# A change to a kernel

A Trainium2 kernel in raw Bass. Each change is traced through the code before it is run; then its result is given, and at the end why.

## The inputs

From the reference program:

~~~python
D_MODEL = 1024
BATCH = 1
SEQ = 1024
DEPTH = 1
N_MIXERS = 2
N_HYENA_LAYERS = (DEPTH + N_MIXERS - 1) // N_MIXERS
N_NA_LAYERS = DEPTH // N_MIXERS
GRID_W = 64
RMS_EPS = 1e-6
HY_SHORT_CONV = 3
HY_EMB_DIM = 33
HY_N_BANDS = (HY_EMB_DIM - 1) // 2
HY_FILTER_WIDTH = 64
HY_FAST_DECAY_PCT = 0.3
HY_SLOW_DECAY_PCT = 1.5
HY_DECAY_TARGET = 1e-2
NA_HEADS = 16
NA_HEAD_DIM = D_MODEL // NA_HEADS
NA_KH = 8
NA_KW = 16
FFN_HIDDEN = -(-8 * D_MODEL // (3 * 256)) * 256
CTX_LEN = 256
GLA_HEADS = 4
GLA_DK = 128
GLA_DV = 256
GLA_KW = GLA_HEADS * GLA_DK
GLA_VW = GLA_HEADS * GLA_DV
GATE_RANK = 16
GATE_NORM = 16.0
CHUNK = 64
ROPE_BASE = 10000.0
POOL_WINDOWS = (2, 4, 8, 16)
POOL_GROUPS = 4
POOL_W = D_MODEL
POOL_GW = POOL_W // POOL_GROUPS
EPS = 1e-6
IN_SPLITS = (GLA_KW, GLA_KW, GLA_VW, GLA_VW, GATE_RANK, GATE_RANK, POOL_W, POOL_W, D_MODEL, D_MODEL)
D_IN = 2 * GLA_KW + 2 * GLA_VW + 2 * GATE_RANK + 2 * POOL_W + 2 * D_MODEL
_drawn_inputs = setup_inputs
def setup_inputs(seed=0):
    out = dict(first_inputs(seed))
    for name, value in second_inputs(seed + 1).items():
        if name != "x":
            out[name + "_2"] = value
    return out
def setup_inputs(seed=0):
    import zlib
    import numpy as np
    out = dict(_drawn_inputs(seed))
    spreads = {}
    factors = {'norm_mix': 2.866,
     'norm_ffn': 10.955,
     'norm_final': 7.892,
     'hy_b_in': 3.208,
     'hy_conv_b': 3.071,
     'hy_f_b1': 8.0,
     'hy_f_b2': 8.0,
     'hy_f_b3': 8.0,
     'hy_f_freq': 8.0,
     'hy_decay': 3.054,
     'b_mod_2': 4.713,
     'hy_b_out': 8.0,
     'ctx_2': 3.375,
     'gla_norm_g_2': 5.334,
     'pool_scale_2': 5.01}
    for name, (base, spread) in spreads.items():
        noise = np.random.default_rng([zlib.crc32(name.encode()), seed]).standard_normal(out[name].shape)
        drawn = base * np.exp(spread * noise) if base else spread * noise
        out[name] = __import__('jax').numpy.asarray(drawn.astype(out[name].dtype))
    for name, factor in factors.items():
        out[name] = (out[name] * factor).astype(out[name].dtype)
    return out
~~~

## The kernel

This version passes the check below. Parts that the changes do not touch are left out, as marked.

~~~python
from contextlib import ExitStack
import numpy as np
import concourse.bass as bass
from concourse import mybir
F32 = mybir.dt.float32
F32R = mybir.dt.float32r
ACT = mybir.ActivationFunctionType
ALU = mybir.AluOpType
ds = bass.ds
P = 128
D = 1024
T = 1024
KT = D // P
# ... lines 14 to 29 left out
PAD = 8
# ... lines 31 to 59 left out
PAIRS = N2 // 2
# ... lines 61 to 69 left out
ZPANELS = range(4, 16)
def tap_values_of(n):
    return range(2 * (n - 6), 2 * (n - 5)) if 6 <= n < 14 else ()
# ... lines 73 to 75 left out
for _n in ZPANELS:
    ZTAP += [("panel", _n)] + [("value", _m) for _m in tap_values_of(_n)] + [("spread", _m) for _m in tap_spreads_of(_n)]
def ztap_aux(*job):
    return len([j for j in ZTAP[:ZTAP.index(job)] if j[0] != "panel"]) + 1
PHASES = [("mlp0", 1, 0), ("zin0", 1, 1), ("zin1", 1, 1), ("norm1", 1, 0), ("zin2", 1, 1), ("mlp1", 1, 0),
          ("zin3", 1, 1), ("mlp2", 1, 0), ("ztap", len(ZTAP), len(ZPANELS)), ("sfwd", len(SFWD), X0_SFWD),
          ("spec", 0, 0), ("inv", len(INV), 0), ("wout", 8, 8), ("first", 1, 1), ("norm2", 1, 0), ("second", 3, 3)]
# ... lines 83 to 94 left out
def item(kind, j, i=0):
    return RING.index((kind, j, i))
Q_JUMP = item("f", S_END - 1)
# ... lines 98 to 110 left out
TS = T // 2
J0, N0, A0 = {}, {}, {}
# ... lines 113 to 122 left out
assert N0["wout"] % 2 == 0
# ... lines 124 to 136 left out
    def wait(self, but=0):
        self.eng.wait_ge(self.sem, self.base + (self.n - but))
    def link(self, ins):
        self.do(ins)
        self.wait()
# ... lines 142 to 146 left out
def program(nc, d, out):
    ctx = ExitStack()
    with ctx:
# ... lines 150 to 161 left out
        RA = RH + 65536
        RX = RA + 65536
        RT = RX + 32768
        assert o_small + 568 <= o_raw and RT + 18880 <= nc.sbuf_usable_end
        K = 1024
# ... lines 167 to 179 left out
        H = at("H", [P, 2, KT, T], RH, F32R)
# ... lines 181 to 194 left out
        Hf = H[:, :, :, :].bitcast(F32)
        T2h = at("T2h", [P, 2, 4, TS], RA, F32R)
        T2t = at("T2t", [P, 2, 4, TS], RA)
        T3h = at("T3h", [P, 2, 4, TS], RA + 32 * K, F32R)
        T3t = at("T3t", [P, 2, 4, TS], RA + 32 * K)
        T4h = [at("T4hi", [P, 4, TS], RA + 24 * K, F32R), at("T4lo", [P, 4, TS], RA + 56 * K, F32R)]
        T4t = at("T4t", [P, 4, TS], RA + 56 * K)
        S1w, S2w = (at(f"S{x + 1}w", [P, 4, P], RT + 4 * K + 2 * K * x) for x in range(2))
# ... lines 203 to 212 left out
        S = at("S", [P, KT, T], RA)
# ... lines 214 to 284 left out
        act_chain, dve_chain = sem("act_chain"), sem("dve_chain")
# ... lines 286 to 309 left out
        class NormSems:
            def __init__(self, tag, chain=True, split=True, tiles=True):
# ... lines 312 to 316 left out
                if split:
                    self.hi, self.lo = sem(f"hi_{tag}"), sem(f"lo_{tag}")
        n1, n2 = NormSems("mix", tiles=False), NormSems("ffn", tiles=False)
        n3, ncx, n4 = NormSems("x2"), NormSems("ctx"), NormSems("fin2", split=False)
        nf1 = NormSems("fin", chain=False, split=False)
# ... lines 322 to 334 left out
        gr_in = [(filt_in, 208), (sem("gr_in1"), 0), (sem("gr_in2"), 0)]
        bs_in = [(sem("bs_in"), 0), (s1_out[0], 16 * (N2 // 4)), (s1_out[1], 16 * (N2 // 4))]
        kf_in = [(x_in[1 + u], 16) for u in range(3)] + [(g1_out[u], 16 * (N2 // 2 + N2 // 4)) for u in range(2)]
        def landed(ring, g):
            s, b = ring[g % len(ring)]
            return s, b + 16 * (g // len(ring) + 1)
        y_out = [sem(f"y_out{u}") for u in range(3)]
        y_late = sem("y_late")
        Y_HALVES = range(GROUPS - 2, GROUPS)
        def y_stored(g):
            return y_out[g % 3], 16 * (g // 3 + 1)
        def y_rows(g):
            b = 64 * (g % 2) + 32 * (g // 8) + g // 2 % 4
            return slice(b, b + 29, 4)
        skip_made, y_made, y_hi, y_lo = sem("skip_made"), sem("y_made"), sem("y_hi"), sem("y_lo")
        xr_in = sem("xr_in")
        gx_hi, gx_lo, gx0 = n2.hi, n2.lo, KT
        lrt_made, shift_made = n1.r0, n1.var
        R3 = ROT[1]
        shift_lr = cv[:, 0:1]
        sg_made, ff_prod, ff_hi, ff_lo = (sem(x) for x in ("sg_made", "ff_prod", "ff_hi", "ff_lo"))
        q_hi, q_lo, q_done, q_sum = (arg_made, 3), (tabs_made, N2), (decay_made, N2), (hb_made, 1)
        v1_made, u_made, d_out = (tap_sum, N2), (c_made, 24), (s_made, KT)
        t_sum, t_hi, t_lo = (skip_made, KT), (y_made, KT), (sn_made, PAIRS)
        t1_sum, t1_lo = (y_hi, KT), (y_lo, KT)
        gate_part, silu_part = (n1.sq, KT), (n1.acc, KT + 2)
# ... lines 361 to 367 stand in the diff
            kind, j, i = RING[m]
            if kind == "d":
                return quarter(wraw, i)
            return {0: quarter(wraw, 0), 2: quarter(wraw, 3), 5: quarter(wraw, 1)}[i]
        def panel_of(kind, j):
            return N0[f"{kind}{j}"]
        def raw_landed(n):
            return raw_in[n % 2], 16 * (n // 2 + 1)
        def d_done(j, o):
            if ("d", j, 0) in RING:
                return past(q_done, item("d", j, o // 2) + 1) if o % 2 else past(d_out, D_OUTS[j] + o // 2 + 1)
            if o % 4 == 3:
                return panel_done, N0[f"d{j}"] + o // 4 + 1
            return past(d_out, D_OUTS[j] + o - o // 4 + 1)
        def a_tile(f):
            return 4 + f % 2 if f < S_END else f - S_END
        def gate_panel(f):
            return ("first", 0) if f == 0 else ("second", 1) if f == 1 else (f"f{f}", 0)
        def up_panel(f):
            return ("second", 0) if f == 0 else ("second", 2) if f == 1 else (f"f{f}", 1)
        x_spilled, rot_in, cx_in = sem("x_spilled"), sem("rot_in"), sem("cx_in")
        gate_abs, gate_ln, wup_in = sem("gate_abs"), sem("gate_ln"), sem("wup_in")
        dif_made, exp_made, qk_made = sem("dif_made"), sem("exp_made"), sem("qk_made")
        key_hi_used = sin_made
        kdc_made, colexp = sem("kdc_made"), sem("colexp")
        state_made, sco_made = sem("state_made"), sem("sco_made")
# ... lines 394 to 424 left out
        def heads_pe(pe, h, free, panel_mm, first=False):
# ... lines 426 to 444 left out
            for k in range(KT + lag):
                if k < KT:
# ... lines 447 to 449 left out
                    last = panel_mm(p(3), n0 % 2, H, T, 8, (n3.lo, 0) if first else None, part=range(k, k + 1))
# ... lines 451 to 558 left out
        def heads_act(act, h, ch, first=False, last=False):
# ... lines 560 to 672 left out
        def heads_dve(dve, h, ch, first=False, last=False):
# ... lines 674 to 687 left out
            ch.link(V_.tensor_tensor(TT[1][:, :], TT[1][:, :], TT[0][:, :], ALU.subtract))
# ... lines 689 to 694 left out
            ch.link(V_.tensor_tensor(TT[3][:, :], TT[3][:, :], TT[2][:, :], ALU.subtract))
# ... lines 696 to 698 left out
            ch.link(V_.tensor_tensor(TT[3][:, :], TT[3][:, :], TT[2][:, :], ALU.subtract))
# ... lines 700 to 708 left out
            ch.link(V_.tensor_tensor(BBC[:, :, :], BBC[:, :, :], KDC[:, :, :], ALU.subtract))
# ... lines 710 to 715 left out
            ch.link(V_.tensor_tensor(BBC[:, 1, :], BBC[:, 1, :], KDC[:, 1, :], ALU.subtract))
# ... lines 717 to 719 left out
            for dr, t in ((0, TT[0]), (1, TT[3])):
                ch.link(V_.tensor_tensor(by_chunk(t[:, :]), by_chunk(BB[dr][:, :]), at_col(BB[dr][:, :], mids[dr]),
                                         ALU.subtract))
                V_.tensor_scalar(t[:, :], t[:, :], CLAMP, -CLAMP, ALU.min, ALU.max).then_inc(dif_made, 1)
            for dr in range(2):
                ch.do(V_.tensor_tensor(by_chunk(KDC[:, dr, :]), by_chunk(BBC[:, dr, :]), at_col(BBC[:, dr, :], mids[dr]),
                                       ALU.subtract))
            ch.wait()
            V_.tensor_scalar(KDC[:, :, :], KDC[:, :, :], CLAMP, -CLAMP, ALU.min, ALU.max).then_inc(dif_made, 1)
            for dr in range(2):
                ch.do(V_.tensor_tensor(dcol[dr][:, 0:8], BB[dr][:, ends[dr]::CH], BB[dr][:, mids[dr]::CH], ALU.subtract))
                i_ = V_.tensor_tensor(dcol[dr][:, 8:10], BBC[:, dr, ends[dr]::CH], BBC[:, dr, mids[dr]::CH], ALU.subtract)
# ... lines 732 to 811 left out
            if last:
                for q in range(2):
# ... lines 814 to 816 left out
                    V_.tensor_tensor(A[:, 1, O_ORDER[q], :], TT[q][:, :], A[:, 0, O_ORDER[q], :].bitcast(F32),
                                     ALU.subtract).then_inc(za_lo, 1)
# ... lines 819 to 833 left out
        def _(sp):
# ... lines 835 to 850 left out
            def panels(lo, hi):
                assert lo >= 2 and (hi - lo) % 2 == 0
                with sp.Fori(0, (hi - lo) // 2) as i:
                    for u in range(2):
                        n = lo + u + i * 2
                        sp.wait_ge(split_made, n - 1)
                        panel(n, (lo + u) % 2)
# ... lines 858 to 864 left out
            sp.wait_ge(n1.lo, KT)
# ... lines 866 to 902 left out
            for n in ZPANELS:
# ... lines 904 to 916 left out
            for m in range(N2):
# ... lines 918 to 924 left out
                if m == 11:
# ... lines 926 to 931 left out
                    sp.wait_ge(split_made, N0["wout"])
# ... lines 933 to 942 left out
            sp.wait_ge(panel_done, N0["wout"])
# ... lines 944 to 950 left out
            n = N0["wout"]
# ... lines 952 to 959 left out
            panels(N0["wout"] + 2, N0["second"] + 1)
# ... lines 961 to 980 left out
            def split_panels(lo, hi):
                for n in range(lo, hi):
# ... lines 983 to 991 left out
            sp.wait_ge(n2.lo, KT)
            for a in range(2):
                sp.dma_start(b12[:, a, :, :], Hf[:, a, 0:4, TS:T]).then_inc(b12_moved, 16)
            n = N0[f"f{S_FIRST}"]
            split_panels(N0["f2"], n + 2)
            def ring_panel(n, kind, j, i):
                sp.wait_ge(*past(q_lo, item(kind, j, i) + 1))
# ... lines 999 to 1077 left out
        def _(pool):
# ... lines 1079 to 1081 left out
            nc.gpsimd.tensor_tensor(wlo[:, 0, :, :], wraw[:, 0, :, :], whi[:, 0, :, :].bitcast(F32), ALU.subtract
                                    ).then_inc(split_made, 1)
            pool.wait_ge(split_made, 2)
            def pair(i, quick=False):
                for s in range(2):
# ... lines 1087 to 1092 left out
                    nc.gpsimd.tensor_tensor(wlo[:, s, :, :], wraw[:, s, :, :], whi[:, s, :, :].bitcast(F32),
                                            ALU.subtract).then_inc(split_made, 1)
            def rest(pairs_lo, pairs_hi):
                with pool.Fori(pairs_lo, pairs_hi) as i:
                    pair(i)
            rest(1, N0["wout"] // 2)
# ... lines 1099 to 1108 left out
            sub, add = ALU.subtract, ALU.add
            tt = nc.gpsimd.tensor_tensor
            def split(n):
                s = n % 2
                pool.wait_ge(*raw_landed(n))
                pool.wait_ge(panel_done, n - 1)
                nc.gpsimd.tensor_copy(whi[:, s, :, :], wraw[:, s, :, :]).then_inc(hi_made, 1)
                pool.wait_ge(hi_made, n + 1)
                tt(wlo[:, s, :, :], wraw[:, s, :, :], whi[:, s, :, :].bitcast(F32), sub).then_inc(split_made, 1)
            n_sum = 0
            def sum_(out, a, b, op):
                nonlocal n_sum
                tt(out, a, b, op).then_inc(t_sum[0], 1)
                n_sum += 1
                return n_sum
            def summed(n):
                pool.wait_ge(*past(t_sum, n))
            def moving_sums(k):
                sum_(T3t[:, 1, k, :], Hf[:, 0, k, TS:T], Hf[:, 1, k, TS:T], add)
                n = sum_(T3t[:, 0, k, :], Hf[:, 0, k + 4, TS:T], Hf[:, 1, k + 4, TS:T], add)
                sum_(T2t[:, 1, k, :], Hf[:, 0, k, 0:TS], Hf[:, 1, k, 0:TS], add)
                summed(n)
                n = sum_(T3t[:, 1, k, :], T3t[:, 0, k, :], T3t[:, 1, k, :], sub)
                sum_(T4t[:, k, :], Hf[:, 0, k + 4, 0:TS], Hf[:, 1, k + 4, 0:TS], add)
                summed(n)
                n = sum_(T2t[:, 1, k, :], T2t[:, 1, k, :], T3t[:, 1, k, :], add)
                summed(n)
                return sum_(T4t[:, k, :], T4t[:, k, :], T2t[:, 1, k, :], sub)
            def moving_low(k):
                for q, (lo, hi) in enumerate(((T3h[:, 1, k, :], T3h[:, 0, k, :]), (T2h[:, 1, k, :], T2h[:, 0, k, :]),
                                              (T4h[1][:, k, :], T4h[0][:, k, :]))):
                    pool.wait_ge(*past(t_hi, 3 * T_ORDER.index(k) + q + 1))
                    src = (T3t[:, 1, k, :], T2t[:, 1, k, :], T4t[:, k, :])[q]
                    tt(lo, src, hi.bitcast(F32), sub).then_inc(t_lo[0], 1)
            def first_sums(k):
                n = sum_(Ht[:, 1, k, TS:T], Hf[:, 0, k, TS:T], Hf[:, 1, k, TS:T], add)
                summed(n)
                n = sum_(Ht[:, 0, k, TS:T], Hf[:, 0, k, 0:TS], Hf[:, 1, k, 0:TS], add)
                summed(n)
                return sum_(Ht[:, 1, k, TS:T], Ht[:, 1, k, TS:T], Ht[:, 0, k, TS:T], sub)
            def first_low(k):
                pool.wait_ge(*past(t_hi, 12 + k + 1))
                tt(H[:, 1, k, TS:T], Ht[:, 1, k, TS:T], Hf[:, 0, k, TS:T], sub).then_inc(t_lo[0], 1)
            def weight_sums(f):
                n, q = panel_of("f", f), 4 * (f - S_FIRST)
                pool.wait_ge(*raw_landed(n + 1))
                if f > S_FIRST:
                    pool.wait_ge(*past(q_lo, item("f", f - 1, 6) + 1))
                tt(S1w[:, :, :], quarter(wraw, 2), quarter(wraw, 3), add).then_inc(q_sum[0], 1)
                pool.wait_ge(*raw_landed(n))
                pool.wait_ge(*past(q_sum, q + 1))
                tt(S2w[:, :, :], S1w[:, :, :], quarter(wraw, 0), sub).then_inc(q_sum[0], 1)
                tt(S3w[:, :, :], quarter(wraw, 0), quarter(wraw, 2), sub).then_inc(q_sum[0], 1)
            def low(m, src):
# ... lines 1163 to 1173 stand in the diff
                low(m + 3, S1w[:, :, :])
                pool.wait_ge(*past(q_sum, q + 3))
                low(m + 4, S3w[:, :, :])
                low(m + 5, raw_quarter(m + 5))
                pool.wait_ge(*past(q_sum, q + 4))
# ... lines 1179 to 1202 stand in the diff
                if f % 2 == 0:
                    m = item("d", f - 2)
                    for i in range(4):
                        low(m + i, raw_quarter(m + i))
            pool.sem_inc(hi_made, RING_PANELS)
            pool.sem_inc(split_made, RING_PANELS)
            n = N0[f"f{S_END}"]
            pool.wait_ge(*past(q_done, item("f", S_END - 1, 3) + 1))
            for k in range(4):
                pool.dma_start(H[:, :, k, TS:T], b12[:, :, k, :]).then_inc(b12_back[0], 16)
            for u in range(2):
                pool.wait_ge(*raw_landed(n + u))
                pool.wait_ge(*past(q_done, max(Q_LAST[2 * u], Q_LAST[2 * u + 1]) + 1))
                nc.gpsimd.tensor_copy(whi[:, u, :, :], wraw[:, u, :, :]).then_inc(hi_made, 1)
                pool.wait_ge(hi_made, n + u + 1)
                tt(wlo[:, u, :, :], wraw[:, u, :, :], whi[:, u, :, :].bitcast(F32), sub).then_inc(split_made, 1)
            rest(N0[f"d{S_END - 2}"] // 2, V_PANEL // 2)
            with pool.Fori(0, HEADS) as h:
                for q in range(HP // 2):
                    pair(h * (HP // 2) + (V_PANEL // 2 + q), quick=(q == 0))
            rest(V_PANEL // 2 + HEADS * HP // 2, NSPLIT // 2)
            if NSPLIT % 2:
                n = NSPLIT - 1
                pool.wait_ge(raw_in[0], (n // 2 + 1) * 16)
                pool.wait_ge(panel_done, n - 1)
                nc.gpsimd.tensor_copy(whi[:, 0, :, :], wraw[:, 0, :, :]).then_inc(hi_made, 1)
                pool.wait_ge(hi_made, n + 1)
                nc.gpsimd.tensor_tensor(wlo[:, 0, :, :], wraw[:, 0, :, :], whi[:, 0, :, :].bitcast(F32), ALU.subtract
# ... lines 1231 to 1250 left out
start=(q == 0 and w is whi and a == 0), stop=(q == nk - 1 and w is wlo))
# ... lines 1252 to 1291 left out
            project("zin0", 0, (n1.lo, 0))
# ... lines 1293 to 1452 left out
            def output(u, part=range(KT)):
                n = N0["wout"] + u
                if part[0] == 0:
                    pe.wait_ge(split_made, n + 1)
                    free("wout", u)
                last = panel_mm(ps[slot("wout", u)], n % 2, A, T, 8, (y_lo, 0), part=part)
# ... lines 1459 to 1465 left out
            project("first", 0, (n2.lo, 0))
            norm_sums("norm2", (TT[2], n2, KT + 2))
            project("second", 0)
            norm_spread("norm2", n2, nr)
# ... lines 1470 to 1489 left out
            def down(j):
                ph, ring = f"d{j}", ("d", j, 0) in RING
                for o in range(KT):
                    if ring:
                        m = item("d", j, o // 2)
# ... lines 1495 to 1512 left out
            def seven(f):
                ph, m0, q = f"f{f}", item("f", f), f - S_FIRST
# ... lines 1515 to 1569 left out
            pe.wait_ge(ncx.lo, KT)
# ... lines 1571 to 1638 left out
        def _(act):
# ... lines 1640 to 1713 left out
            for n in ZPANELS:
                o = ztap_job("panel", n)
                if n == ZPANELS[0]:
                    filter_layer(2)
                middle(evac[slot("ztap", o)], turn("ztap", o) + 1, n, (ca, cb_)[n % 2], n // 2 + 8 + 8 * (n % 2))
                if n == ZPANELS[0]:
                    for m in tap_values_of(n + 1):
# ... lines 1721 to 1723 left out
                for m in tap_values_of(n):
# ... lines 1725 to 1732 left out
                for m in tap_values_of(n + 1) if n > ZPANELS[0] else ():
# ... lines 1734 to 1816 left out
            residual_squares("wout", n2, X, "norm_ffn")
            rsqrt(n2)
            act.wait_ge(n2.rb, 1)
# ... lines 1820 to 1831 left out
            def moving_high(k, ready):
                act.wait_ge(*ready)
                for q, (hi, src) in enumerate(((T3h[:, 0, k, :], T3t[:, 1, k, :]), (T2h[:, 0, k, :], T2t[:, 1, k, :]),
                                               (T4h[0][:, k, :], T4t[:, k, :]))):
                    A_(hi, src, ACT.Copy).then_inc(t_hi[0], 1)
# ... lines 1837 to 1839 left out
            def high(m):
                kind, j, i = RING[m]
                n = panel_of(kind, j)
                if kind == "d":
                    act.wait_ge(*raw_landed(n + i // 2))
                    src = raw_quarter(m)
                elif i in (0, 2, 5):
                    act.wait_ge(*raw_landed(n + (i == 2)))
                    src = raw_quarter(m)
                else:
                    act.wait_ge(*past(q_sum, 4 * (j - S_FIRST) + {1: 2, 3: 1, 4: 3, 6: 4}[i]))
                    src = {1: S2w, 3: S1w, 4: S3w, 6: S2w}[i][:, :, :]
                if QPREV[m] is None:
                    act.wait_ge(panel_done, N0[f"d{S_FIRST - 3}"] + QSLOT[m] // 2 + 1)
                else:
                    act.wait_ge(*past(q_done, QPREV[m] + 1))
                A_(quarter(whi, QSLOT[m]), src, ACT.Copy).then_inc(q_hi[0], 1)
            def highs(lo, hi):
                for m in range(lo, min(hi, len(RING))):
                    high(m)
            def seven_act(f):
                m, q, ph = item("f", f), f - S_FIRST, f"f{f}"
                highs(m + 4, m + 5)
                act.wait_ge(*past(q_done, m + 1))
                act.wait_ge(ff_prod, f)
                A_(TT[0][:, 0:TS], ps[slot(ph, 0)][:, 0:TS], ACT.Copy).then_inc(v1_made[0], 1)
                highs(m + 5, m + 10)
                act.wait_ge(*past(gate_part, 2 * q + 1))
                A_(TT[0][:, 0:TS], TT[0][:, 0:TS], ACT.Silu).then_inc(silu_part[0], 1)
                highs(m + 10, m + 11)
# ... lines 1870 to 1883 stand in the diff
            first_high(2, past(t1_sum, 3))
            first_high(3, past(t1_sum, 4))
            ff_high(S_FIRST - 1)
            highs(1, 4)
            for f in range(S_FIRST, S_END):
                seven_act(f)
                if f % 2 == 0:
                    m = item("d", f - 2)
                    highs(m + 4, m + 8)
                    ff_high(f)
                else:
                    ff_high(f)
            act.wait_ge(crep_in, 32)
            A_(crep[:, :], crep[:, :], ACT.Silu).then_inc(silu_c, 1)
            for f in range(S_END, FTILES - 2):
                ff_silu(f)
                ff_high(f)
            act.wait_ge(cx_in, 32)
            for k in range(KT):
                square(ncx, CX[:, k, :], k, SS)
            ff_silu(FTILES - 2)
            ff_high(FTILES - 2)
            rsqrt(ncx, 2, cv, cr)
            ff_silu(FTILES - 1)
            ff_high(FTILES - 1)
            norm_hi(ncx, lambda k: HC[0][:, k, :], lambda k: mod[:, k, 1:2], SS)
# ... lines 1910 to 1945 left out
            act.wait_ge(n3.lo, KT - 1)
# ... lines 1947 to 2052 left out
        def _(dve):
# ... lines 2054 to 2075 left out
            def norm_tiles(n, phase, src, gain, hi=None, lo=None, shift=None, ring=TT, width=T):
                r = ps[slot(phase, 0)][:, 0:width]
                def low(k):
                    dve.wait_ge(n.hi, k + 1)
                    V_.scalar_tensor_tensor(out=lo(k), in0=ring[k % 2][:, :], scalar=shift(k), in1=hi(k).bitcast(F32),
                                            op0=ALU.add, op1=ALU.subtract).then_inc(n.lo, 1)
                dve.wait_ge(n.rb, 1)
                for k in range(KT):
                    if k >= 2 and hi is not None:
                        dve.wait_ge(n.lo, k - 1)
                    V_.scalar_tensor_tensor(out=src(k) if hi is None else ring[k % 2][:, :], in0=src(k),
                                            scalar=gain(k), in1=r, op0=ALU.mult, op1=ALU.mult).then_inc(n.h, 1)
                    if k and hi is not None:
                        low(k - 1)
                dve.wait_ge(n.h, KT)
                dve.sem_inc(evac[slot(phase, 0)], 1)
                if hi is not None:
                    low(KT - 1)
# ... lines 2094 to 2099 left out
            def argument_turns(l):
# ... lines 2101 to 2106 left out
                ch.link(V_.tensor_scalar(fu[:, :], fu[:, :], MAGIC, None, ALU.subtract))
# ... lines 2108 to 2112 left out
            def gained_lo(n, e, src, lo, hi, gain):
                dve.wait_ge(n.hi, e + 1)
                V_.scalar_tensor_tensor(out=lo, in0=src, scalar=gain, in1=hi.bitcast(F32), op0=ALU.mult, op1=ALU.subtract
                                        ).then_inc(n.lo, 1)
# ... lines 2117 to 2130 left out
            V_.tensor_tensor(wlo[:, 1, :, :], wraw[:, 1, :, :], whi[:, 1, :, :].bitcast(F32), ALU.subtract
# ... lines 2132 to 2154 left out
                if h:
                    V_.tensor_tensor(S[:, ds(e, 1), :].rearrange("p a t -> p (a t)"), ca[:, :], cb_[:, :],
                                     ALU.mult).then_inc(s_made, 1)
                    dve.wait_ge(s_made, e + 1)
            def first_z(n):
                ph = f"zin{n}"
                s = slot(ph, 0)
                z_tile(ps[s], evac[s], turn(ph, 0) + 1, n, n // 2 + 8 + 8 * (n % 2), (zp, zq)[n % 2])
            first_z(0)
            first_z(1)
            for h in range(2):
                s_conv(h, 0, h, (zp, zq)[h])
            first_z(2)
            argument_turns(1)
            argument_rest(1)
            first_z(3)
            for h in range(2):
                s_conv(2 + h, 1, h, (zp, zq)[h])
            ch.link(V_.memset(gacc[:, :], 0.0))
            def tap_made(m):
                o = ztap_job("value", m)
                dve.wait_ge(aux_done, A0["ztap"] + ztap_aux("value", m))
                dve.wait_ge(decay_made, m + 1)
                V_.tensor_tensor(tap[m % 4][:, :], ps[slot("ztap", o)][:, :], tap[m % 4][:, :], ALU.mult
                                 ).then_inc(evac[slot("ztap", o)], 1)
            def tap_added(m):
# ... lines 2181 to 2186 stand in the diff
                if n == ZPANELS[0]:
                    argument_turns(2)
                    argument_rest(2)
# ... lines 2190 to 2196 stand in the diff
                        o = ztap_job("spread", m)
                        dve.wait_ge(aux_done, A0["ztap"] + ztap_aux("spread", m))
                        if m:
                            dve.wait_ge(g1_out[0], 16 * (m // 2))
                        V_.tensor_copy(gsp[0][:, :], ps[slot("ztap", o)][:, :]).then_inc(evac[slot("ztap", o)], 1)
            def x0_conv(f):
                conv(f + 16, f, ca[:, :], G0[:, f, :])
            def signal_rows(i):
                for u in range(2):
                    m, o = 2 * i + u, sfwd_job("dft", i, u)
                    dve.wait_ge(aux_done, A0["sfwd"] + sfwd_aux("dft", i, u))
                    if m % 4 >= 2:
                        dve.wait_ge(g1_out[u], 16 * (N2 // 2 + m // 4))
                    elif m >= 4:
                        dve.wait_ge(s1_out[u], 16 * (m // 4))
                    V_.tensor_copy(sa[m % 4][:, :], ps[slot("sfwd", o)][:, :]).then_inc(evac[slot("sfwd", o)], 1)
            for kind, *j in SFWD:
                if kind == "panel":
                    o = sfwd_job("panel", j[0])
                    if j[0]:
                        x0_conv(j[0] - 1)
                    z_tile(ps[slot("sfwd", o)], evac[slot("sfwd", o)], turn("sfwd", o) + 1, N0["sfwd"] + j[0], j[0])
                elif kind == "norm":
                    o = sfwd_job("norm")
                    dve.wait_ge(aux_done, A0["sfwd"] + sfwd_aux("norm"))
                    V_.reciprocal(rn[:, :].rearrange("p (c e) -> p c e", c=2),
# ... lines 2223 to 2238 left out
            def y_lo_of(e):
                dve.wait_ge(y_hi, e + 1)
                V_.tensor_tensor(A[:, 1, e, :], TT[2 + e % 2][:, :], A[:, 0, e, :].bitcast(F32), ALU.subtract
# ... lines 2242 to 2244 left out
                s, y = slot("inv", o), TT[2 + e % 2]
                dve.wait_ge(skip_made, e + 1)
                if e >= 2:
                    dve.wait_ge(y_lo, e - 1)
                dve.wait_ge(aux_done, A0["inv"] + o + 1)
                V_.scalar_tensor_tensor(out=y[:, :].rearrange("p (a b) -> p a b", b=N2),
                                        in0=ps[s][:, :].rearrange("p (b a) -> p a b", a=HALF),
                                        scalar=rn[:, e:e + 1], in1=TT[e % 2][:, :].rearrange("p (a b) -> p a b", b=N2),
                                        op0=ALU.mult, op1=ALU.add).then_inc(evac[s], 1)
                dve.wait_ge(evac[s], turn("inv", o) + 1)
                V_.tensor_tensor(y[:, :], y[:, :], G0[:, e, :], ALU.mult).then_inc(y_made, 1)
                if e:
                    y_lo_of(e - 1)
            y_lo_of(KT - 1)
            dve.wait_ge(y_lo, KT)
            sum_start(n2, TT[2][:, :])
            dve.wait_ge(xr_in, 16)
            with dve.Fori(0, 2) as i:
                for u in range(4):
                    e = i * 4 + u
                    dve.wait_ge(panel_done, e + (N0["wout"] + 1))
                    x = X[:, ds(e, 1), :].rearrange("p a t -> p (a t)")
                    V_.scalar_tensor_tensor(out=x, in0=ps[slot("wout", u)][:, :], scalar=vcol("b_out", e), in1=x,
                                            op0=ALU.add, op1=ALU.add).then_inc(evac[slot("wout", u)], 1)
                    dve.wait_ge(evac[slot("wout", u)], turn("wout", u, i, 4) + 1)
                    gained_lo(n2, e, x, H[:, 1, ds(e, 1), :].rearrange("p a t -> p (a t)"),
# ... lines 2271 to 2276 stand in the diff
                gs, us = slot(ga, gu), slot(ua, uu)
                dve.wait_ge(panel_done, N0[ga] + gu + 1)
                V_.tensor_tensor(TT[0][:, :], ps[gs][:, :], TT[3][:, :], ALU.mult).then_inc(evac[gs], 1)
                dve.wait_ge(panel_done, N0[ua] + uu + 1)
                V_.tensor_tensor(TT[2][:, :], ps[us][:, :], TT[3][:, :], ALU.mult).then_inc(evac[us], 1)
                dve.wait_ge(evac[us], turn(ua, uu) + 1)
                dve.wait_ge(sg_made, f + 1)
                V_.tensor_tensor(TT[2][:, :], TT[2][:, :], TT[0][:, :], ALU.mult).then_inc(ff_prod, 1)
            def ff_low(f):
                dve.wait_ge(ff_hi, f + 1)
                V_.tensor_tensor(A[:, 1, a_tile(f), :], TT[2][:, :], A[:, 0, a_tile(f), :].bitcast(F32),
                                 ALU.subtract).then_inc(ff_lo, 1)
                dve.wait_ge(ff_lo, f + 1)
            def d_evac(j, o):
                ph = f"d{j}"
                dve.wait_ge(*d_done(j, o))
                V_.tensor_tensor(X[:, o, :], ps[slot(ph, o)][:, :], X[:, o, :], ALU.add).then_inc(evac[slot(ph, o)], 1)
            def seven_dve(f):
                ph, m, q = f"f{f}", item("f", f), f - S_FIRST
                sa_, sb_ = slot(ph, 0), slot(ph, 1)
                a, b = ps[sa_], ps[sb_]
                ca_, cb2 = slice(0, TS), slice(TS, T)
                dve.wait_ge(*past(v1_made, q + 1))
                dve.wait_ge(*past(q_done, m + 2))
                V_.tensor_tensor(TT[0][:, cb2], b[:, cb2], TT[0][:, ca_], ALU.add).then_inc(u_made[0], 1)
                if f % 2 == 0:
                    ff_low(f - 1)
                dve.wait_ge(*past(q_done, m + 5))
                dve.wait_ge(*past(u_made, 2 * q + 1))
                ch.link(V_.tensor_tensor(TT[2][:, ca_], b[:, cb2], TT[0][:, cb2], ALU.add))
                ch.link(V_.tensor_tensor(TT[0][:, cb2], a[:, cb2], TT[0][:, cb2], ALU.add))
                V_.tensor_tensor(TT[2][:, cb2], a[:, cb2], TT[2][:, ca_], ALU.add).then_inc(u_made[0], 1)
                V_.tensor_tensor(TT[2][:, ca_], b[:, ca_], TT[2][:, ca_], ALU.add).then_inc(evac[sb_], 1)
                dve.wait_ge(*past(q_done, m + 6))
                ch.link(V_.tensor_tensor(TT[0][:, ca_], a[:, ca_], TT[0][:, ca_], ALU.add))
                V_.tensor_tensor(TT[0][:, ca_], TT[0][:, ca_], TT[3][:, ca_], ALU.mult).then_inc(gate_part[0], 1)
                dve.wait_ge(evac[sb_], turn(ph, 1) + 1)
                dve.wait_ge(*past(u_made, 2 * q + 2))
                ch.link(V_.tensor_tensor(TT[2][:, :], TT[2][:, :], TT[3][:, :], ALU.mult))
                dve.wait_ge(*past(silu_part, q + 1))
                ch.link(V_.tensor_tensor(TT[2][:, ca_], TT[2][:, ca_], TT[0][:, ca_], ALU.mult))
                dve.wait_ge(*past(q_done, m + 7))
                V_.tensor_tensor(TT[0][:, cb2], a[:, cb2], TT[0][:, cb2], ALU.add).then_inc(evac[sa_], 1)
                dve.wait_ge(evac[sa_], turn(ph, 0) + 1)
                V_.tensor_tensor(TT[0][:, cb2], TT[0][:, cb2], TT[3][:, cb2], ALU.mult).then_inc(gate_part[0], 1)
                dve.wait_ge(sg_made, f + 1)
                V_.tensor_tensor(TT[2][:, cb2], TT[2][:, cb2], TT[0][:, cb2], ALU.mult).then_inc(ff_prod, 1)
            def first_sum(k):
                ch.link(V_.tensor_tensor(Ht[:, 1, k, TS:T], Hf[:, 0, k, TS:T], Hf[:, 1, k, TS:T], ALU.add))
                ch.link(V_.tensor_tensor(Ht[:, 0, k, TS:T], Hf[:, 0, k, 0:TS], Hf[:, 1, k, 0:TS], ALU.add))
                V_.tensor_tensor(Ht[:, 1, k, TS:T], Ht[:, 1, k, TS:T], Ht[:, 0, k, TS:T], ALU.subtract
                                 ).then_inc(t1_sum[0], 1)
            def first_low(k):
# ... lines 2330 to 2355 stand in the diff
                    i_ = V_.tensor_tensor_reduce(mprod[:, :], mw[f % 2][:, :], crep[:, w * D:(w + 1) * D], 1.0, 0.0,
                                                 ALU.mult, ALU.add, macc[:, f % 8, w:w + 1])
                    if w:
                        i_.then_inc(mod_used, 1)
                        dve.wait_ge(mod_used, f + 1)
                    else:
                        ch.link(i_)
                if f % 8 == 7:
                    ch.link(V_.tensor_tensor(mod[:, f - 7:f + 1, :], macc[:, :, :],
                                             vec[:, VEC["b_mod"] + f - 7:VEC["b_mod"] + f + 1].unsqueeze(2)
                                             .to_broadcast([P, 8, 2]), ALU.add))
            for f in range(2, S_FIRST):
                ff_product(f)
                if f % 2 == 0:
                    for o in range(KT):
                        d_evac(f - 2, o)
                        if f == S_FIRST - 1:
                            if o == 0:
                                dve.wait_ge(b12_moved, 64)
                                first_sum(2)
                            if o == 2:
                                first_sum(3)
                            if o == 4:
                                first_low(2)
                            if o == 5:
                                first_low(3)
                ff_low(f)
            for f in range(S_FIRST, S_END):
                seven_dve(f)
                if f % 2 == 0:
                    for o in range(KT):
                        d_evac(f - 2, o)
                    ff_low(f)
            dve.sem_inc(panel_done, RING_PANELS)
            ff_low(S_END - 1)
            dve.wait_ge(silu_c, 1)
            for f in range(S_END, FTILES - 2):
                for m in MOD_AT[f]:
                    modulation(m)
                ff_product(f)
                ff_low(f)
# ... lines 2397 to 2408 left out
            ff_product(FTILES - 2)
            ff_low(FTILES - 2)
            norm_rstd(ncx, "normc", cv[:, :], cr[:, :], cq[:, :])
            dve.sem_inc(evac[slot("normc", 0)], 1)
            ff_product(FTILES - 1)
            ff_low(FTILES - 1)
# ... lines 2415 to 2424 left out
            def gx_low(e):
                dve.wait_ge(gx_hi, gx0 + e + 1)
                V_.scalar_tensor_tensor(out=H[:, 1, e, :], in0=X[:, e, :], scalar=gfm[:, e:e + 1],
                                        in1=H[:, 0, e, :].bitcast(F32), op0=ALU.mult, op1=ALU.subtract
# ... lines 2429 to 2445 left out
            def hx(k):
                if k >= 2:
                    dve.wait_ge(n3.lo, k - 1)
                V_.scalar_tensor_tensor(out=TT[2 + k % 2][:, :], in0=X[:, k, :], scalar=gfm[:, k:k + 1],
                                        in1=R3[:, :], op0=ALU.mult, op1=ALU.mult).then_inc(n3.h, 1)
            def hx_lo(k):
                dve.wait_ge(n3.hi, k + 1)
                V_.scalar_tensor_tensor(out=H[:, 1, k, :], in0=TT[2 + k % 2][:, :], scalar=mod[:, k, 0:1],
                                        in1=H[:, 0, k, :].bitcast(F32), op0=ALU.add, op1=ALU.subtract).then_inc(n3.lo, 1)
# ... lines 2455 to 2478 left out
            for q, t in enumerate(O_ORDER):
# ... lines 2480 to 2485 left out
                V_.tensor_tensor(A[:, 1, t, :], src[:, :], A[:, 0, t, :].bitcast(F32), ALU.subtract).then_inc(za_lo, 1)
# ... lines 2487 to 2501 left out
            for g, w in enumerate(POOL_WINDOWS):
                dve.wait_ge(pool_in, 32 * (g + 1))
                for u in range(2):
# ... lines 2505 to 2512 left out
                    lo = PAD - w // 2
                    ch.link(V_.tensor_tensor(pd[u][:, :], src[:, lo:lo + T], icnt[:, :], ALU.mult))
                    V_.tensor_tensor(pd[u][:, :], pd[u][:, :], up[u][:, PAD:PAD + T], ALU.subtract).then_inc(pd_made, 1)
                    dve.wait_ge(pd_made, 2 * g + u + 1)
                for m in range(2):
# ... lines 2518 to 2523 left out
                    V_.tensor_tensor(A[:, 1, 2 * g + m, :], TT[2 + m][:, :], A[:, 0, 2 * g + m, :].bitcast(F32),
                                     ALU.subtract).then_inc(pb_lo, 1)
# ... lines 2526 to 2529 left out
            with dve.Fori(0, KT // 4) as i:
                for u in range(4):
# ... lines 2532 to 2539 left out
                    V_.tensor_tensor(H[:, 1, ds(e, 1), :].rearrange("p a t -> p (a t)"), t[:, :],
                                     H[:, 0, ds(e, 1), :].rearrange("p a t -> p (a t)").bitcast(F32), ALU.subtract
# ... lines 2542 to 2589 left out
def _constants():
# ... lines 2591 to 2606 left out
    r, n2 = np.arange(P)[:, None], np.arange(N2)[None, :]
    tok = np.where(r < HALF, N2 * r + n2, N2 * (N1 - r) - n2)
# ... lines 2609 to 2641 left out
    for g, wd in enumerate(POOL_WINDOWS):
        lo = np.clip(tt - wd // 2, 0, T - 1)
        hi = np.clip(tt + (wd - 1 - wd // 2), 0, T - 1)
        icnt[g] = 1.0 / (hi - lo + 1)
# ... lines 2646 to 2648 left out
def _layout(x):
# ... lines 2650 to 2675 left out
    def add(w, f, rows=slice(None)):
# ... lines 2677 to 2694 left out
    low = np.zeros((D, 48), np.float32)
    low[:, 0:16] = wi2[:, lr:lr + 16]
    low[:, 32:48] = wi2[:, lr + 16:lr + 32]
    out.append(panel(low))
# ... lines 2699 to 2737 left out
~~~

## The check

Each version is built for the chip and then run in the instruction-level simulator with its race detector on. The run must end, and the outputs must be finite and agree with the reference within bounds. A version can fail by a data race, a semaphore race, a deadlock, NaN or inf, wrong values, a read of memory that it has not written, or a refusal by the build. The simulator fills memory that was never written with NaN and refuses most reads of bytes that still belong to an earlier tile.

## Change 1, to the kernel above

~~~diff
--- before.py
+++ after.py
@@ -361,7 +361,7 @@
         b12_moved, b12_back = feat_in, (y_late, 16 * len(Y_HALVES))
         def past(sem_base, n):
             return sem_base[0], sem_base[1] + n
-        T_ORDER = (0, 2, 1, 3)
+        T_ORDER = (0, 2, 3, 1)
         def quarter(w, s):
             return w[:, s // 2, 4 * (s % 2):4 * (s % 2) + 4, :]
         def raw_quarter(m):
@@ -1163,11 +1163,12 @@
                 pool.wait_ge(*past(q_hi, m + 1))
                 s = QSLOT[m]
                 tt(quarter(wlo, s), src, quarter(whi, s).bitcast(F32), sub).then_inc(q_lo[0], 1)
-            def weight_quarters(f):
+            def weight_quarters(f, made=0):
                 m, q = item("f", f), 4 * (f - S_FIRST)
-                low(m, raw_quarter(m))
-                pool.wait_ge(*past(q_sum, q + 2))
-                low(m + 1, S2w[:, :, :])
+                if not made:
+                    low(m, raw_quarter(m))
+                    pool.wait_ge(*past(q_sum, q + 2))
+                    low(m + 1, S2w[:, :, :])
                 pool.wait_ge(*past(q_lo, m + 2))
                 tt(S2w[:, :, :], quarter(wraw, 1), S2w[:, :, :], sub).then_inc(q_sum[0], 1)
                 low(m + 2, raw_quarter(m + 2))
@@ -1179,24 +1180,31 @@
                 low(m + 6, S2w[:, :, :])
             s0 = S_FIRST
             n = N0["first"]
-            rest(N0["wout"] // 2, (n + 4) // 2)
+            rest(N0["wout"] // 2, (n + 2) // 2)
+            split(n + 2)
             pool.wait_ge(n2.lo, KT)
             moving_sums(2)
+            split(n + 3)
+            moving_sums(3)
             split(n + 4)
             moving_low(2)
-            split(n + 5)
-            moving_sums(3)
-            split(n + 6)
             moving_low(3)
-            split(n + 7)
+            for u in range(5, 8):
+                split(n + u)
+            pool.wait_ge(*past(t1_sum, 2))
             pool.wait_ge(panel_done, N0[f"f{s0 - 1}"] + 2)
             pool.wait_ge(b12_moved, 64)
             for k in range(2):
                 first_sums(k)
+            n, m = N0[f"f{s0}"], item("f", s0)
+            pool.wait_ge(*raw_landed(n))
+            low(m, raw_quarter(m))
             weight_sums(s0)
+            pool.wait_ge(*past(q_sum, 2))
+            low(m + 1, S2w[:, :, :])
             for k in range(2):
                 first_low(k)
-            weight_quarters(s0)
+            weight_quarters(s0, 2)
             for f in range(s0 + 1, S_END):
                 weight_sums(f)
                 weight_quarters(f)
@@ -1870,14 +1878,14 @@
                 act.wait_ge(*past(gate_part, 2 * q + 2))
                 A_(TT[0][:, TS:T], TT[0][:, TS:T], ACT.Silu).then_inc(sg_made, 1)
             moving_high(0, past(t1_sum, 1))
+            moving_high(2, past(t_sum, 7))
             ff_silu(0)
             ff_high(0)
-            moving_high(2, past(t_sum, 7))
+            moving_high(3, past(t_sum, 14))
             moving_high(1, past(t1_sum, 2))
             ff_silu(1)
             ff_high(1)
             ff_silu(2)
-            moving_high(3, past(t_sum, 14))
             high(0)
             first_high(0, past(t_sum, 14 + 3))
             first_high(1, past(t_sum, 14 + 6))
@@ -2181,6 +2189,7 @@
                 dve.wait_ge(tabs_made, m + 1)
                 V_.tensor_tensor(gacc[:, :], tabs[m % 2][:, :], gacc[:, :], ALU.add).then_inc(tap_sum, 1)
                 dve.wait_ge(tap_sum, m + 1)
+            FIRST_TAPS = [n for n in ZPANELS if tap_values_of(n)][0]
             for n in ZPANELS:
                 o = ztap_job("panel", n)
                 z_tile(ps[slot("ztap", o)], evac[slot("ztap", o)], turn("ztap", o) + 1, n, n // 2 + 8 + 8 * (n % 2))
@@ -2190,7 +2199,7 @@
                 for m in tap_values_of(n):
                     tap_made(m)
                 s_conv(n, n // 2, n % 2)
-                for m in tap_values_of(n):
+                for m in tap_values_of(n) if n > FIRST_TAPS + 1 else range(4) if n > FIRST_TAPS else ():
                     tap_added(m)
                 for m in tap_spreads_of(n):
                     if m % 2 == 0:
@@ -2271,6 +2280,16 @@
                               H[:, 0, ds(e, 1), :].rearrange("p a t -> p (a t)"), vcol("norm_ffn", e))
                     add_square(n2, e, TT[2][:, :], TT[u % 2][:, :])
             norm_rstd(n2, "norm2", nv[:, 0:8], nr[:, 0:8], nq[:, 0:8])
+            def moving_sums(k):
+                ch.link(V_.tensor_tensor(T3t[:, 1, k, :], Hf[:, 0, k, TS:T], Hf[:, 1, k, TS:T], ALU.add))
+                ch.link(V_.tensor_tensor(T3t[:, 0, k, :], Hf[:, 0, k + 4, TS:T], Hf[:, 1, k + 4, TS:T], ALU.add))
+                ch.link(V_.tensor_tensor(T2t[:, 1, k, :], Hf[:, 0, k, 0:TS], Hf[:, 1, k, 0:TS], ALU.add))
+                ch.link(V_.tensor_tensor(T3t[:, 1, k, :], T3t[:, 0, k, :], T3t[:, 1, k, :], ALU.subtract))
+                ch.link(V_.tensor_tensor(T4t[:, k, :], Hf[:, 0, k + 4, 0:TS], Hf[:, 1, k + 4, 0:TS], ALU.add))
+                ch.link(V_.tensor_tensor(T2t[:, 1, k, :], T2t[:, 1, k, :], T3t[:, 1, k, :], ALU.add))
+                V_.tensor_tensor(T4t[:, k, :], T4t[:, k, :], T2t[:, 1, k, :], ALU.subtract).then_inc(t1_sum[0], 1)
+            dve.wait_ge(n2.lo, KT)
+            moving_sums(0)
             dve.wait_ge(evac[slot("norm2", 0)], turn("norm2", 0) + 1)
             def ff_product(f):
                 (ga, gu), (ua, uu) = gate_panel(f), up_panel(f)
@@ -2330,26 +2349,19 @@
                 dve.wait_ge(*past(t_hi, 12 + k + 1))
                 V_.tensor_tensor(H[:, 1, k, TS:T], Ht[:, 1, k, TS:T], Hf[:, 0, k, TS:T], ALU.subtract
                                  ).then_inc(t1_lo[0], 1)
-            def moving_sums(k):
-                ch.link(V_.tensor_tensor(T3t[:, 1, k, :], Hf[:, 0, k, TS:T], Hf[:, 1, k, TS:T], ALU.add))
-                ch.link(V_.tensor_tensor(T3t[:, 0, k, :], Hf[:, 0, k + 4, TS:T], Hf[:, 1, k + 4, TS:T], ALU.add))
-                ch.link(V_.tensor_tensor(T2t[:, 1, k, :], Hf[:, 0, k, 0:TS], Hf[:, 1, k, 0:TS], ALU.add))
-                ch.link(V_.tensor_tensor(T3t[:, 1, k, :], T3t[:, 0, k, :], T3t[:, 1, k, :], ALU.subtract))
-                ch.link(V_.tensor_tensor(T4t[:, k, :], Hf[:, 0, k + 4, 0:TS], Hf[:, 1, k + 4, 0:TS], ALU.add))
-                ch.link(V_.tensor_tensor(T2t[:, 1, k, :], T2t[:, 1, k, :], T3t[:, 1, k, :], ALU.add))
-                V_.tensor_tensor(T4t[:, k, :], T4t[:, k, :], T2t[:, 1, k, :], ALU.subtract).then_inc(t1_sum[0], 1)
             def moving_low(k):
                 for q, (lo, src, hi) in enumerate(((T3h[:, 1, k, :], T3t[:, 1, k, :], T3h[:, 0, k, :]),
                                                    (T2h[:, 1, k, :], T2t[:, 1, k, :], T2h[:, 0, k, :]),
                                                    (T4h[1][:, k, :], T4t[:, k, :], T4h[0][:, k, :]))):
                     dve.wait_ge(*past(t_hi, 3 * T_ORDER.index(k) + q + 1))
                     V_.tensor_tensor(lo, src, hi.bitcast(F32), ALU.subtract).then_inc(t1_lo[0], 1)
-            dve.wait_ge(n2.lo, KT)
-            for f in range(2):
-                moving_sums(f)
-                ff_product(f)
-                moving_low(f)
-                ff_low(f)
+            ff_product(0)
+            moving_low(0)
+            ff_low(0)
+            moving_sums(1)
+            ff_product(1)
+            moving_low(1)
+            ff_low(1)
             def modulation(f, mw=mw, crep=crep, mprod=mprod):
                 dve.wait_ge(mod_in[f % 2], 16 * (f // 2 + 1))
                 for w in range(2):
~~~

### Trace

**1. Inventory, in diff order.**
- `T_ORDER` (0,2,1,3) -> (0,2,3,1): index used in `t_hi` waits.
- `weight_quarters(f, made=0)`: can skip the first two `low` calls (`q_lo`, `q_sum`).
- Pool start: `rest` ends one pair sooner, with `split(n+2)` and `split(n+3)` placed around `moving_sums(2)` and `(3)`. A `t1_sum` wait is added, and `low(m)`, `low(m+1)` come earlier for s0.
- Scalar queue: `moving_high` order 0,2,3,1.
- `FIRST_TAPS`, and the `tap_added` calls of the first tap panel deferred (`tap_sum`, `tabs`).
- Vector queue: `moving_sums` defined earlier; `moving_sums(0)` runs before the norm2 evacuation wait; the f loop is unrolled.

**2. Does `t_hi` still name the right tile?** Scalar issues 0, 2, 3, 1, three increments each: k=0 gives 1..3, k=2 gives 4..6, k=3 gives 7..9, k=1 gives 10..12. Waits use `3 * T_ORDER.index(k) + q + 1`: Pool `moving_low(2)` 4..6, `moving_low(3)` 7..9, Vector `moving_low(1)` 10..12. Each matches. `first_high` follows with 13..16, and `first_low` waits for 12+k+1. The tensor queue's waits on these tiles are not printed.

**3. Panel coverage.** `rest(N0["wout"] // 2, (n + 2) // 2)`: "wout" has 8 panels and N0["wout"] is even by the assert, so n is even. The loop covers up to n+1. Then n+2, n+3, n+4 and `range(5, 8)` follow: every panel to n+7 once, in order. `split` waits for `raw_landed(n)`, `panel_done >= n-1` and `hi_made >= n+1`, so slot n%2 is free of panel n-2 and the high half has landed.

**4. Which panels are they?** `if f == S_FIRST - 1` sits under `if f % 2 == 0`, and the Pool wait at f{s0-1} follows n+7. "first" is n, "second" n+1..n+3, f2 n+4 and n+5, d0 n+6 and n+7. So S_FIRST = 3 is consistent, and item("f",3) is 0, matching `high(0)`.

**5. Deadlock around sums and splits?**
- Pool `split(n+2)` needs panel n, which needs `n2.lo`, from Vector alone. `moving_sums(2)` brings `t_sum` to 7.
- Scalar: `moving_high(0)` needs `t1_sum` 1, from Vector's `moving_sums(0)`; `moving_high(2)` needs 7; then `ff_silu(0)`, `ff_high(0)`.
- Vector `ff_product(0)` needs panels n and n+1 and `sg_made` 1. Nothing later on Pool is needed.
- Pool `split(n+3)` needs `panel_done >= n+2`, panel n+1 done, already required by `ff_product(0)`. Then `moving_sums(3)` gives 14.
- Scalar `moving_high(3)` takes 14; `moving_high(1)` takes `t1_sum` 2. Vector reaches `moving_sums(1)` after `moving_low(0)` (t_hi 3) and `ff_low(0)` (ff_hi 1), both issued by Scalar earlier.
- `ff_product(1)` needs panels n+2, n+3, whose splits precede any Pool wait on t_hi. Pool's `split(n+4)` needs panel n+2 only. Its `moving_low(3)` needs t_hi 9, which Scalar issues right after `ff_high(0)`.
No cycle appears on the printed lines.

**6. Is Vector's `moving_sums(0)` too early?** It now precedes `evac[slot("norm2")]`. It reads `Hf`, complete by `dve.wait_ge(n2.lo, KT)`. It writes T tiles in RA, over the A region that wout read. The wout loop waited for `panel_done` up to N0["wout"]+8, so all eight panels are finished. It touches neither TT[3] nor the norm2 PSUM slot. TT tiles were already live beside T tiles in `ff_product(0)`/`moving_low(0)`. `ff_product(0)` still follows the evacuation wait. Same-queue read-after-write is covered because each step before the last is a `ch.link`, consistent with the Trainium skill's VectorE page on DRAIN not making that safe.

**7. Do T tiles meet `ff` tiles in A?** T2 spans RA..+16K, T4hi 24..32K, T3 32..48K, T4lo 56..64K. For f below `S_END`, `a_tile` gives 4 and 5: 16..24K and 48..56K. These are disjoint.

**8. Could Pool `first_sums(0..1)` overwrite H that Vector `moving_sums(0..1)` still reads?** The new `pool.wait_ge(*past(t1_sum, 2))` orders exactly these; `b12_moved` 64 covers the copies, and `panel_done` of f2 + 2 covers the matmuls. For k = 2, 3 the roles swap: Vector `first_sum(2)` runs after `ff_product(2)`, which waits for f2's panels, whose `split(n+5)` comes after Pool's `moving_low` calls. `moving_low(3)` waited on t_hi, released by Scalar only after `t_sum` 14, so those reads are finished.

**9. The early `low` calls.** `low(0)` waits for `q_hi` 1. Scalar `high(0)` needs the raw panel and a `panel_done` in d0; d0 needs the Pool splits to n+7, all earlier. `low(1)` waits for `q_hi` 2, yet Scalar runs `first_high(0..3)`, `ff_high(2)` before `highs(1, 4)`. Does that need Pool's `first_low`, now behind `low(1)`? `first_high(0)` and `(1)` need t_sum 17 and 20 from `first_sums`, already issued. `first_high(2)` and `(3)` need t1_sum 3 and 4 from Vector `first_sum` at o=0 and o=2, following d0 results. `high(1)` needs q_sum 2, from `weight_sums` before `low(1)`. Vector's `first_low(2)` waits for t_hi 15 only. No need for `first_low(0)` is found, provided seven(3) comes after d0, as the d0 wait inside `high` implies.

**10. Counts in the quarters.** `weight_quarters(s0, 2)` skips the two made quarters, waits `q_lo` 2 (satisfied by `low(0)`, `low(1)`), then rewrites S2w. Scalar's read of S2w in `high(1)` is ordered through `q_hi` 2. `low(0)` reads quarter 0 of `wraw`, landed by `raw_landed(n)`; its `wlo` slot was freed by the `panel_done` wait in `high(0)`. q_lo goes 1..7 as before. Later f use made=0, unchanged.

**11. Reused semaphores.** `t1_sum` lives on `y_hi` base KT; its earlier waiters are Vector's own `y_lo_of`, finished before. `t_sum`, `t_hi` start after `n2.lo`, beyond all inverse-stage uses. No early satisfaction is seen.

**12. Deferred taps.** `FIRST_TAPS` is 6. n=4,5: none. n=6: taps 0,1 made, none added. n=7: 2,3 made, then `range(4)` added. n=8..13: two each. n=14,15: empty. Total 4 + 12 = 16, each once, in order. `tap[m % 4]` has four buffers, so 2 and 3 do not overwrite 0 and 1; `tap_added` reads `tabs`, not `tap`. Is there a cycle over the two `tabs`? Tabs 0 and 1 need no earlier sum. Tab 2 must wait for sum 0, which Vector performs at n=7 after `tap_made(2)`, `(3)`; these need decays 2 and 3, prepared by Scalar in its n=6 trip (`tap_values_of(n + 1)`), before tab 2. `s_conv` for n=7 needs Scalar's `middle` for n=7, ahead of tabs in that trip. Then sum 0 frees tab 2, and the sequence proceeds. Scalar's exact waits there are not printed.

**13. Operands.** Pool touches only SBUF tiles in the moved calls; no new tile or dtype is introduced.

**14. Weighing.** No printed line yields a fault. The riskiest new access is Pool's `first_sums(0..1)` over H that Vector reads, closed by `past(t1_sum, 2)`; the riskiest new wait is `low(1)` before `first_low`, closed by Scalar's order. Residual doubt lies in the unseen tensor-queue waits that may use `T_ORDER` and in the unseen tab waits. The forecast is a pass.

Verdict before the run: it passes the check (chance of passing: 85 in 100).

### Result

The version passed the check.

## Why change 1 passed

A near version failed with a data race:

~~~text
RaceCondition: Single-core race (core 0)
WRITE(Ht_80) without proper synchronization with prior op READ(H_63) which is DVE instruction #309, but this WRITE is only synchronized with DVE instructions through #304.
Prior Instruction I-15775 : DVE TensorTensor wait:S[ff_lo]>=1 out=[dt.float32@T3t_84_set+2560:[[4096, 128], [1, 512]]] in=[dt.float32@H_63_set+1536:[[16384, 128], [1, 512]], dt.float32@H_63_set+9728:[[16384, 128], [1, 512]]] op=AluOpType.add  update:S[dve_chain]++1
[cut]
~~~

From that version to this one:

~~~diff
--- before.py
+++ after.py
@@ -1192,4 +1192,5 @@
             for u in range(5, 8):
                 split(n + u)
+            pool.wait_ge(*past(t1_sum, 2))
             pool.wait_ge(panel_done, N0[f"f{s0 - 1}"] + 2)
             pool.wait_ge(b12_moved, 64)
~~~

The change removes a hidden order. Before it, Scalar issued `moving_high(1, past(t1_sum, 2))` before `moving_high(3, past(t_sum, 14))`, so Pool's `moving_low(3)` waited for `t_hi` 10 to 12. Those increments came only after Vector's `moving_sums(1)`. With `T_ORDER = (0, 2, 3, 1)`, `moving_low(3)` waits for 7 to 9, which carry nothing about `moving_sums(1)`. Pool then reaches `first_sums(0)` and `first_sums(1)`, which write `Ht`, the same bytes as `H`.

The line that keeps this right is `pool.wait_ge(*past(t1_sum, 2))`. The near version differs by that line alone. Its message names a DVE read of `H_63` at +1536 and +9728 that writes `T3t` at +2560. These are k = 1 in `T3t[:, 1, k, :]` and `Hf[:, 0, k, TS:T], Hf[:, 1, k, TS:T]`, the first instruction of `moving_sums(1)`. The message names the written tile, `Ht_80`, but the writing instruction is cut; it is likely Pool's first sum into `Ht[:, 1, 1, TS:T]`, also +9728. The write was ordered only through DVE #304, and the read is #309. The `panel_done` and `b12_moved` waits that remained did not cover it.

The rule, from the message, is that a write needs a wait chain reaching the last read of those bytes on every other engine. `t1_sum` 2 is posted by the last instruction of `moving_sums(1)`, after all its linked reads.

On a chip. No chip run of this version is shown, and a pass in the simulator leaves that open.

The trace in hindsight. The forecast was right. Step 8 decided it: it asked whether Pool's first sums could overwrite H under Vector's reads and closed that with the `t1_sum` wait, which the near version's race confirms. It did not say that the old `T_ORDER` gave this order through `moving_low(3)`. Step 12 rested partly on left-out Scalar lines for the decay and tab order, step 9 on left-out lines for where seven(3) stands, and step 11 on left-out users of the shared semaphores. The pass settles, for the checker, the doubts of step 14 about the tensor queue's waits and the tab waits.

To carry over. When a change reorders the producers behind a counted semaphore, check which other engine's reads the old count carried transitively, and whether an explicit wait now covers them before the buffer is overwritten.
